# A change to a kernel

A Trainium2 kernel in Tile. Each change is traced through the code before it is run; then its result is given, and at the end why.

## The inputs

From the reference program:

~~~python
D_MODEL = 1024
BATCH = 1
SEQ = 1024
DEPTH = 2
GRID_W = 64
CTX_LEN = 256
N_EVEN = (DEPTH + 1) // 2
N_ODD = DEPTH // 2
EPS = 1e-6
ML_HEADS = 4
ML_DK = 64
ML_DV = 128
ML_CHUNK = 64
SC_WIDTH = D_MODEL // 2
CONV_K = 3
HYB_SIZES = (ML_HEADS * ML_DK, ML_HEADS * ML_DK, ML_HEADS * ML_DV, ML_HEADS * ML_DV, 4 * ML_HEADS, SC_WIDTH, SC_WIDTH, SC_WIDTH)
HYB_IN = sum(HYB_SIZES)
HYB_OUT = ML_HEADS * ML_DV + SC_WIDTH
ATT_HEADS = 16
KV_HEADS = 4
HEAD_DIM = 64
ATT_IN = (ATT_HEADS + 2 * KV_HEADS) * HEAD_DIM
Q_BLOCK = 128
ROPE_THETA = 10000.0
MLP_HIDDEN = 4 * D_MODEL
kernel_name = "hybrid_mlstm_conv_gqa_dit_trunk"
_drawn_inputs = setup_inputs
def setup_inputs(seed: int = 0) -> dict:
    key = jax.random.key(seed)
    ks = jax.random.split(key, 20)
    nrm = lambda k, shape, s: jax.random.normal(k, shape, jnp.float32) * s
    d = D_MODEL
    ig_b = nrm(ks[11], (N_EVEN, 2, ML_HEADS), 0.1)
    fg_b = jnp.linspace(3.0, 6.0, ML_HEADS, dtype=jnp.float32)[None, None, :] + nrm(ks[12], (N_EVEN, 2, ML_HEADS), 0.1)
    return {
        "x": nrm(ks[0], (BATCH, SEQ, d), 1.0),
        "c": nrm(ks[1], (BATCH, d), 1.0),
        "ctx": nrm(ks[2], (BATCH, CTX_LEN, d), 1.0),
        "c_ctx": nrm(ks[3], (d,), 1.0),
        "ada_w": nrm(ks[4], (DEPTH, d, 6 * d), d ** -0.5),
        "ada_b": nrm(ks[5], (DEPTH, 6 * d), 0.02),
        "norm1_g": 1.0 + nrm(ks[6], (DEPTH, d), 0.05),
        "norm2_g": 1.0 + nrm(ks[7], (DEPTH, d), 0.05),
        "mlp_w1": nrm(ks[8], (DEPTH, d, MLP_HIDDEN), d ** -0.5),
        "mlp_w2": nrm(ks[9], (DEPTH, MLP_HIDDEN, d), MLP_HIDDEN ** -0.5),
        "hyb_w_in": nrm(ks[10], (N_EVEN, d, HYB_IN), d ** -0.5),
        "hyb_gate_b": jnp.stack([ig_b, fg_b], axis=2).reshape(N_EVEN, 4 * ML_HEADS),
        "mlstm_norm_g": 1.0 + nrm(ks[13], (N_EVEN, ML_HEADS * ML_DV), 0.05),
        "conv_w": nrm(ks[14], (N_EVEN, CONV_K, SC_WIDTH), CONV_K ** -0.5),
        "hyb_w_out": nrm(ks[15], (N_EVEN, HYB_OUT, d), HYB_OUT ** -0.5),
        "att_w_in": nrm(ks[16], (N_ODD, d, ATT_IN), d ** -0.5),
        "q_norm_g": 1.0 + nrm(ks[17], (N_ODD, HEAD_DIM), 0.05),
        "k_norm_g": 1.0 + nrm(ks[18], (N_ODD, HEAD_DIM), 0.05),
        "att_w_out": nrm(ks[19], (N_ODD, ATT_HEADS * HEAD_DIM, d), (ATT_HEADS * HEAD_DIM) ** -0.5),
    }
def setup_inputs(seed=0):
    import zlib
    import numpy as np
    out = dict(_drawn_inputs(seed))
    spreads = {}
    factors = {'mlstm_norm_g': 6.503, 'q_norm_g': 8.0, 'k_norm_g': 8.0}
    for name, (base, spread) in spreads.items():
        noise = np.random.default_rng([zlib.crc32(name.encode()), seed]).standard_normal(out[name].shape)
        drawn = base * np.exp(spread * noise) if base else spread * noise
        out[name] = __import__('jax').numpy.asarray(drawn.astype(out[name].dtype))
    for name, factor in factors.items():
        out[name] = (out[name] * factor).astype(out[name].dtype)
    return out
~~~

## The kernel

This version passes the check below. Parts that the changes do not touch are left out, as marked.

~~~python
from contextlib import ExitStack
from functools import partial
import numpy as np
import concourse.bass as bass
import concourse.tile as tile
from concourse import mybir
from concourse.masks import make_identity
from concourse._compat import with_exitstack
F32 = mybir.dt.float32
F32R = mybir.dt.float32r
AF = mybir.ActivationFunctionType
ALU = mybir.AluOpType
AX = mybir.AxisListType
PSUM = bass.MemoryType.PSUM
DRAM = bass.MemoryType.DRAM
P = 128
D = 1024
SEQ = 1024
CTX = 256
KT = D // P
TBS = [(0, 512), (512, 512), (1024, 256)]
EPS = 1e-6
NEG = -1.0e30
HIDDEN = 4096
KEYS = SEQ + CTX
NTT = KEYS // P
def rope_tables():
    half = 32
# ... lines 29 to 38 left out
def trunk(ctx, tc, a, out):
    nc = tc.nc
    sp, act, dve, pool, pe = nc.sync, nc.scalar, nc.vector, nc.gpsimd, nc.tensor
    def opened(name, bufs=1, space=None, side=None):
        kw = {"space": space} if space is not None else {}
        if side is not None:
            kw["side"] = side
        return tc.tile_pool(name=name, bufs=bufs, reuse_waits="tile", **kw)
    const = ctx.enter_context(opened("const"))
    act_pool = ctx.enter_context(opened("act", 4))
    raw_pool = ctx.enter_context(opened("raw", 3))
    hl_pool = ctx.enter_context(opened("hl", 8))
    wctx = ExitStack()
    ctx.callback(wctx.close)
    hc_pool = wctx.enter_context(opened("hc", 2))
    dram = ctx.enter_context(opened("dram", 1, DRAM))
# ... lines 55 to 57 left out
    def psum():
        return ps_pool.tile([P, 512], F32, name="ps", tag="ps")
    ident = const.tile([P, P], F32, name="ident")
    make_identity(nc, ident)
    ones_f = const.tile([P, P], F32, name="ones_f")
# ... lines 63 to 71 left out
    def split(hi, lo, src, hi_eng=None, lo_eng=None):
        (hi_eng or act.copy)(out=hi, in_=src)
        (lo_eng or pool).tensor_tensor(out=lo, in0=src, in1=hi.bitcast(F32), op=ALU.subtract)
    def load_raw(src, shape):
        r = raw_pool.tile([P] + shape, F32, name="raw", tag="raw")
        sp.dma_start(out=r, in_=src)
        return r
    def load_split(src, shape, lo_eng=None, r=None):
        r = r or load_raw(src, shape)
        hi = hl_pool.tile([P] + shape, F32R, name="whi", tag="hl")
        lo = hl_pool.tile([P] + shape, F32R, name="wlo", tag="hl")
        split(hi, lo, r, lo_eng=lo_eng)
        return hi, lo
    def kt_view(w, c0, n):
        return w[:, c0:c0 + n].rearrange("(kt p) c -> p kt c", p=P)
# ... lines 87 to 91 left out
    sp.dma_start(out=rows1[0:8, :], in_=vec_rows(a["c"][0]))
    sp.dma_start(out=rows1[8:16, :], in_=vec_rows(a["c_ctx"]))
    sp.dma_start(out=rows1[16:64, :], in_=vec_rows(a["ada_b"][0]))
    sp.dma_start(out=rows1[64:72, :], in_=vec_rows(a["norm1_g"][0]))
    sp.dma_start(out=rows1[72:80, :], in_=vec_rows(a["norm1_g"][1]))
    sp.dma_start(out=rows1[80:88, :], in_=vec_rows(a["norm2_g"][0]))
    sp.dma_start(out=rows1[88:96, :], in_=vec_rows(a["norm2_g"][1]))
    sp.dma_start(out=rows1[96:108, :], in_=a["conv_w"][0].rearrange("k (r p) -> (k r) p", p=P))
    rows2 = pre_pool.tile([48, P], F32, name="rows2")
    sp.dma_start(out=rows2, in_=vec_rows(a["ada_b"][1]))
# ... lines 102 to 117 left out
    n1g = [cols[:, 48:56], cols[:, 56:64]]
    n2g = [cols[:, 64:72], cols[:, 72:80]]
    convw = cols[:, 80:92].rearrange("p (k i) -> p k i", k=3)
    pre.close()
    mod = [const.tile([P, 48, 2], F32, name=f"mod{l}") for l in range(2)]
    def ada_chunks(layer, chunks, tiles, rows_of):
        for ch in chunks:
# ... lines 125 to 139 left out
            dve.tensor_tensor(
                out=mod[layer][:, ch * 4:ch * 4 + 4, :],
                in0=tp[:, 0:8].rearrange("p (i w) -> p i w", w=2),
                in1=ada_bias[layer][:, ch * 4:ch * 4 + 4].unsqueeze(2).broadcast_to([P, 4, 2]),
                op=ALU.add,
            )
            yield
    bigs = [act_pool.tile([P, KT, 512], F32, name="ada", tag="act") for _ in range(4)]
    def quarters():
        big = bigs.pop(0)
        for q in range(4):
            yield big[:, q * 2:q * 2 + 2]
# ... lines 152 to 163 stand in the diff
                        accs.append(p.tile([P, 512], F32, name=f"aacc{w}", tag=f"aacc{w}"))
                    for k in range(2):
                        kt = q * 2 + k
                        c = cvec[:, kt, w:w + 1]
                        if kt == 0:
                            dve.tensor_scalar(out=accs[w], in0=r[:, k, :], scalar1=c, scalar2=None, op0=ALU.mult)
                        else:
                            dve.scalar_tensor_tensor(out=accs[w], in0=r[:, k, :], scalar=c, in1=accs[w], op0=ALU.mult, op1=ALU.add)
                yield
            for w in w_of(ch):
                tp = psum()
# ... lines 175 to 180 left out
    def step(it, n=1):
        for _ in range(n):
            if next(it, "end") == "end":
                return
    def norm_cols(layer, which, g):
        t = const.tile([P, 8, 2], F32, name=f"ng{layer}{which}")
        lo = 8 if which == 1 else 32
        n = 1 if (layer, which) == (1, 2) else 2
        dve.scalar_tensor_tensor(
            out=t[:, :, 0:n], in0=mod[layer][:, lo:lo + 8, 0:n], scalar=1.0,
            in1=g.unsqueeze(2).broadcast_to([P, 8, n]), op0=ALU.add, op1=ALU.mult)
        return t
    def new_xT(p, n=3):
        return [p.tile([P, KT, TBS[b][1]], F32, name=f"xT{b}") for b in range(n)]
    xs = ExitStack()
    x_pool = xs.enter_context(opened("x", 1, side="right"))
    xT = new_xT(x_pool)
    def load_x(tt, raw=False):
        src = a["x"][0][tt * P:(tt + 1) * P, :] if tt < 8 else a["ctx"][0][(tt - 8) * P:(tt - 7) * P, :]
        r = raw_pool.tile([P, D], F32, name="xr", tag="raw") if raw else hl_pool.tile([P, D], F32, name="xr", tag="hl")
        sp.dma_start(out=r, in_=src)
        b, off = tt // 4, (tt % 4) * P
        for half in range(2):
            tp = psum()
            for i in range(4):
                kt = half * 4 + i
                pe.transpose(tp[:, i * P:(i + 1) * P], r[:, kt * P:(kt + 1) * P], ident)
            eng = dve.tensor_copy if half else act.copy
            eng(out=xT[b][:, half * 4:half * 4 + 4, off:off + P], in_=tp.rearrange("p (i t) -> p i t", i=4))
    def new_h(b):
        n = TBS[b][1]
        if b < 2:
# ... lines 213 to 232 stand in the diff
        def stat(self):
            p, n = self.p, self.n
            ss = psum()
            pe.matmul(ss[:, 0:n], ones_r, self.hi, start=True, stop=False)
            pe.matmul(ss[:, 0:n], ones_r, self.lo, start=False, stop=True)
            self.rstd = self.keep([P, n], F32, name="rstd")
            act.activation(out=self.rstd, in_=ss[:, 0:n], func=AF.Ln, scale=1.0 / D, bias=eps_t)
            act.activation(out=self.rstd, in_=self.rstd, func=AF.Exp, scale=-0.5)
        def scaled(self, tiles):
            self.xn = [t[:, k, :] for t in tiles for k in range(4)]
            for kt, t in enumerate(self.xn):
                (dve if kt % 2 else pool).tensor_tensor(out=t, in0=self.xt[:, kt, :], in1=self.rstd, op=ALU.mult)
        def modulate(self, h):
            for kt in range(KT):
                hi, lo = h[0][:, kt, :], h[1][:, kt, :]
                ga, sh = self.g[:, kt, 0:1], self.shift[:, kt, 0:1]
                t = self.p.tile([P, self.n], F32, name="t", tag="t", bufs=2)
                if kt % 2:
                    dve.tensor_scalar(out=t, in0=self.xn[kt], scalar1=ga, scalar2=None, op0=ALU.mult)
                    act.activation(out=hi, in_=t, func=AF.Identity, bias=sh)
                    dve.scalar_tensor_tensor(out=lo, in0=t, scalar=sh, in1=hi.bitcast(F32), op0=ALU.add, op1=ALU.subtract)
                else:
                    act.activation(out=t, in_=self.xn[kt], func=AF.Identity, scale=ga, bias=sh)
                    split(hi, lo, t, lo_eng=dve)
        def apply(self):
# ... lines 258 to 264 stand in the diff
                    act.activation(out=hi[:, kt, :], in_=t, func=AF.Identity, bias=sh)
                    dve.scalar_tensor_tensor(out=lo[:, kt, :], in0=t, scalar=sh, in1=hi[:, kt, :].bitcast(F32), op0=ALU.add, op1=ALU.subtract)
                else:
                    pool.tensor_tensor(out=t, in0=self.xt[:, kt, :], in1=self.rstd, op=ALU.mult)
                    act.activation(out=t, in_=t, func=AF.Identity, scale=ga, bias=sh)
                    split(hi[:, kt, :], lo[:, kt, :], t, hi_eng=dve.tensor_copy if kt % 4 == 1 else None, lo_eng=dve)
            return hi, lo
    def mm3(ps, whi, wlo, hhi, hlo, start=True, stop=True, goes_on=False):
        pe.matmul(ps, whi, hhi, start=start, stop=False, skip_group_check=goes_on)
        pe.matmul(ps, whi, hlo, start=False, stop=False, skip_group_check=goes_on)
        pe.matmul(ps, wlo, hhi, start=False, stop=stop, skip_group_check=goes_on)
    def proj(ps, w, h, n):
        for kt in range(KT):
            mm3(ps[:, 0:n], w[0][:, kt, :], w[1][:, kt, :], h[0][:, kt, :], h[1][:, kt, :], kt == 0, kt == KT - 1)
    def add_gated(xT, b, m, ps, layer, gate):
        n, w = TBS[b][1], 0 if b < 2 else 1
        dve.scalar_tensor_tensor(
            out=xT[b][:, m, :], in0=ps[:, 0:n], scalar=mod[layer][:, gate * 8 + m, w:w + 1],
            in1=xT[b][:, m, :], op0=ALU.mult, op1=ALU.add)
# ... lines 284 to 286 left out
    nctx = ExitStack()
    np_ = nctx.enter_context(opened("nrm", 1, side="right"))
    s1 = mod[0][:, 0:8, :]
    norms = {}
    conv_w = lambda i: [load_split(kt_view(w_in, c0 + i * P, P), [KT, P], lo_eng=dve if i < 2 else None) for c0 in (2064, 2576, 1552)]
    def start(b, tts, keep=None):
        for tt in tts:
            load_x(tt, tt in (4, 5, 6))
        nb = Norm(np_, xT[b], b, None, s1, keep)
        norms[b] = nb
        for kt in range(KT):
            nb.square(kt, pool if b == 2 and kt % 2 == 0 else dve)
    def run_all(it):
        for _ in it:
# ... lines 301 to 307 left out
    norms[0].scaled([hc_pool.tile([P, 4, 512], F32, name="xn", tag="hc") for _ in range(2)])
    wc = conv_w(0)
    run_all(ada_chunks(0, (1, 3), quarters, np_rows))
    g1 = norms[0].g = norm_cols(0, 1, n1g[0])
# ... lines 312 to 358 left out
        norms[b].g = g1
        h[b] = norms[b].apply()
    def first(b, j):
        if (b, j) == (0, 0):
            normed(2)
            start(1, range(4, 8))
        if (b, j) == (2, 0):
            normed(1)
# ... lines 367 to 384 left out
    def park(b, layer):
        t = dram.tile([P, KT, TBS[b][1]], F32, name=f"park{layer}{b}")
        for q in range(4):
            sp.dma_start(out=t[:, 2 * q:2 * q + 2, :], in_=xT[b][:, 2 * q:2 * q + 2, :])
        return t
    def unpark(back, parked, b):
        for q in range(4):
            sp.dma_start(out=back[b][:, 2 * q:2 * q + 2, :], in_=parked[b][:, 2 * q:2 * q + 2, :])
    parked0 = [park(b, 0) for b in range(3)]
# ... lines 394 to 404 left out
    sp.dma_start(out=gbias, in_=a["hyb_gate_b"][0].unsqueeze(0).broadcast_to([P, 16]))
    mg = gt.tile([P, 512], F32, name="mg")
    sp.dma_start(out=mg, in_=a["mlstm_norm_g"][0].unsqueeze(0).broadcast_to([P, 512]))
    def tok_slice(tt):
        return tt // 4, (tt % 4) * P
    def load_cols(w, c0, n, lo_eng=None):
# ... lines 411 to 413 left out
        for kt in range(KT):
# ... lines 415 to 425 left out
    for half in (1, 0):
# ... lines 427 to 457 left out
        for f, src in ((0, ig_all), (1, fg_all)):
# ... lines 459 to 488 left out
        seq = gp([1, 2, 8, NTT], F32, name="seq")
# ... lines 490 to 534 left out
        sp.dma_start(out=u_d, in_=un)
        sp.dma_start(out=a_d, in_=av)
        yield
        gcp = psum()
        for k, src in enumerate((tg, wv, ev)):
# ... lines 540 to 543 left out
    for half in range(2):
# ... lines 545 to 578 left out
    mT.append(hc_pool.tile([P, 2, 4, 256], F32R, name="mT2", tag="hc"))
# ... lines 580 to 588 left out
        sp.dma_start(out=ub, in_=u_d[r0:r0 + 4, :].unsqueeze(0).broadcast_to([P, 4, P]))
# ... lines 590 to 601 left out
            kw = mw.tile([P, 4, 64], F32, name="kw", tag="kw", bufs=3)
# ... lines 603 to 609 left out
        first = tt not in kept
# ... lines 611 to 648 left out
        first = step == 0
# ... lines 650 to 679 left out
        sp.dma_start(out=gso, in_=gso_d[tt].rearrange("p (h v) -> p h v", h=4))
# ... lines 681 to 689 left out
    def turn(tt, ht):
# ... lines 691 to 695 left out
        hi, lo = mT[b][:, 0, :, off:off + P], mT[b][:, 1, :, off:off + P]
        split(hi, lo, tv, lo_eng=dve)
    def mlstm_out(b, m, py):
        n, ms = TBS[b][1], slice(m * P, (m + 1) * P)
        for i in range(4):
            mm3(py[:, 0:n], wm[i][0][:, ms], wm[i][1][:, ms], mT[b][:, 0, i, :], mT[b][:, 1, i, :], i == 0, i == 3)
# ... lines 702 to 704 left out
    sc, done, turned = {}, [], []
    nv = len(visits)
    BACK, FILL, NFILL, WHEN = 2, 19, 2, (1, 5)
    held = []
    for n in range(-3, nv + 3 + BACK):
# ... lines 710 to 720 left out
        if len(turned) > BACK or n > nv + 1 and turned:
            turn(*turned.pop(0))
        if done:
            r = done.pop(0)
            if r is not None:
                combine(*r)
                turned.append(r)
        if 0 <= n < nv:
            ub, _, aq, _ = sc.pop(n)
# ... lines 730 to 841 stand in the diff
            if p not in raws:
# ... lines 843 to 849 stand in the diff
                comb(s2, s1, a11, ALU.subtract)
                ss[p] = s1, s2
                v = s2
            elif i == 5:
                v = ss[p][0]
            elif i == 7:
                v = new()
                comb(v, a11, a21, ALU.subtract)
            elif i == 3:
                v = ss.pop(p)[1]
                comb(v, a12, v, ALU.subtract)
# ... lines 861 to 863 left out
        def products(p, i):
            if i in (1, 2, 5):
                bank = psum()
                if i == 1:
                    X[p] = bank
                elif i == 2:
                    Z[p] = bank
                else:
                    Z[p] = bank
# ... lines 873 to 885 stand in the diff
            act.activation(out=c, in_=c, func=AF.Square)
            return c
        def spill(p, i, t):
            sp.dma_start(out=hid_d[p // GROUP][i, :, p % GROUP, :], in_=t)
        def after(p, i):
            if i == 1:
                us[p, 1] = copied(X[p])
            elif i == 2:
                cs[p, 12] = squared(Z[p], us.pop((p, 1)))
            elif i == 6:
                us[p, 6] = copied(X[p])
            elif i == 5:
                us[p, 5] = copied(Z[p])
            elif i == 7:
                cs[p, 21] = squared(X[p], us.pop((p, 5)))
                spill(p, 2, cs[p, 21])
            elif i == 3:
                cs[p, 11] = squared(Z[p], us.pop((p, 6)))
                spill(p, 1, cs[p, 11])
            else:
# ... lines 906 to 912 stand in the diff
                comb(t2, b22, t1, ALU.subtract)
                spill(p, 6, t2)
                comb(b12, b22, b12, ALU.subtract)
                spill(p, 7, b12)
# ... lines 917 to 923 stand in the diff
        for n in range(LOOK):
            prep(*seq[n])
        late = []
        for n, (p, i) in enumerate(seq):
            if n + LOOK < len(seq):
                prep(*seq[n + LOOK])
            products(p, i)
            if n < len(early):
                late.append((p, i))
                if n + 1 == len(early):
                    begin()
                    for x in late:
                        after(*x)
            else:
# ... lines 938 to 944 stand in the diff
        new = lambda: sp_.tile([P, 512], F32, name="ssum", tag="ssum", bufs=10)
        def load(c):
            raws[c] = [act_pool.tile([P, GROUP, D], F32, name=f"w2{e}", tag="act") for e in "eo"]
            for q in range(GROUP):
                for e in range(2):
                    r0 = (2 * (c * GROUP + q) + e) * P
                    sp.dma_start(out=raws[c][e][:, q, :], in_=w2[r0:r0 + P, :])
        def prep(c, i, q):
            if c not in raws:
# ... lines 954 to 976 left out
            ts[c, i, q] = hl_pair(fetched[c, i, q // 2][:, q % 2], [512])
        X, Z = [None] * 4, [None] * 4
        GOES = {1: (0, 1), 2: (0, 1), 6: (0, 0), 5: (1, 0), 7: (1, 0), 3: (0, 0), 4: (1, 1)}
        def one(c, i, q, j):
            banks = X if i in (1, 6, 7, 4) else Z
            if q == 0 and FIRST[i]:
                banks[j] = psum()
            w, t, js = ws[c, i, q], ts[c, i, q], slice(j * P, (j + 1) * P)
            mm3(banks[j], w[:, 0, js], w[:, 1, js], t[:, 0], t[:, 1], FIRST[i] and q == 0, q == GROUP - 1, True)
# ... lines 986 to 991 stand in the diff
        for n, (c, i, q) in enumerate(items):
            if n + LOOK < len(items):
                prep(*items[n + LOOK])
            last = c == NPAIR // GROUP - 1
            if not (last and i == 4):
                for j in range(4):
                    one(c, i, q, j)
            elif q == GROUP - 1:
# ... lines 1000 to 1041 stand in the diff
        wv.extend(load_cols(a["att_w_in"][0], 1280, 256))
        for tt in (8, 9, 0, 1, 2, 3):
            pv = psum() if tt % 2 == 0 else pv
            half = pv[:, tt % 2 * 256:tt % 2 * 256 + 256]
            proj_tok(half, wv, h1, tt, 256)
            held.append((tt, half))
            if len(held) == LASTV:
                last()
        wk.extend(load_cols(a["att_w_in"][0], 1024, 256))
        for tt in (8, 9, 0, 1, 2, 3):
# ... lines 1052 to 1062 stand in the diff
    kst = [ap_.tile([P, 4, 2, TBS[b][1]], F32R, name=f"kst{b}") for b in range(3)]
    vst = ap_.tile([P, NTT * 4, 3, 64], F32R, name="vst")
    q_d = dram.tile([16, P, SEQ], F32, name="q_d")
    def score(k, qa_, nm, ps, pe, dve):
        i, qt, c = k // 12, k // 3 % 4, k % 3
        kv, n = i % 16 // 4, TBS[c][1]
        pe.matmul(ps[:, 0:n], qa_[:, qt * P:(qt + 1) * P], kst[c][:, kv, 0, :], start=True, stop=True)
        dve.tensor_reduce(out=nm[:, qt, c:c + 1], in_=ps[:, 0:n], axis=AX.X, op=ALU.max, negate=True)
    with opened("rope", 1, side="right") as rp:
        tab = hc_pool.tile([P, 2, 2, 8, 64], F32, name="tab", tag="hc")
        spill = hc_pool.tile([P, 4, 4, P], F32R, name="spill", tag="hc")
# ... lines 1074 to 1090 left out
        def heads(ps, tt, which):
            gq, rc, rs_ = gains[:, which], tab[:, which, 0], tab[:, which, 1]
            pv = ps[:, 0:256].rearrange("p (h d) -> p h d", h=4)
            if tt % 2:
                room = lambda i: rp.tile([P, 4, 64], F32, name="ef"[i], tag="ef"[i], bufs=2)
            else:
                room = lambda i: spill[:, 2 + i, tt // 2 % 2 * 2:tt // 2 % 2 * 2 + 2].rearrange("p a (b d) -> p (a b) d", b=2).bitcast(F32)
# ... lines 1098 to 1137 left out
        late = []
# ... lines 1139 to 1185 left out
        for keep in (2, 1, 0):
# ... lines 1187 to 1195 left out
        def __init__(self, engine):
            self.engine = engine
# ... lines 1198 to 1204 left out
    with opened("s", 3, PSUM) as scp, opened("st", 3, PSUM) as stp, opened("av", 2, PSUM) as avp, \
            opened("prob", 4, side="right") as bp, opened("sm", 4, side="right") as sm:
        blocks = [(b, hd) for b in range(2) for hd in range(16)]
        nb = len(blocks)
# ... lines 1209 to 1213 left out
            nms[i] = sm.tile([P, 4, 3], F32, name="nm", tag="nm")
# ... lines 1215 to 1234 left out
            pf = bp.tile([P, 512], F32, name="pf", tag="pf", bufs=PF)
            act_.activation(out=pf, in_=st, func=AF.Exp)
            pts[i, kt] = pf
        def part(i, kt):
            pf = pts[i, kt]
# ... lines 1240 to 1253 left out
        def finish(i):
            b, hd = blocks[i]
            if hd % 2 == 0:
                ofs[0] = ofs.get(0) or raw_pool.tile([P, 2, 512], F32, name="of", tag="raw")
            of, av = ofs[0], avs.pop(i)
            hs = slice((hd % 2) * 64, (hd % 2) * 64 + 64)
            act_.copy(out=of[hs, 0], in_=av[0:64])
            act_.activation(out=of[hs, 1], in_=av[64:128], func=AF.Ln)
            if hd % 2:
                act_.activation(out=of[:, 1], in_=of[:, 1], func=AF.Exp, scale=-1.0)
                outs.append((k + WAIT, i, of))
        def keep(i, of):
# ... lines 1266 to 1268 left out
        chunks = [(i, kt) for i in range(nb) for kt in range(NTT)]
# ... lines 1270 to 1272 left out
        PF, WAIT = 5, 3
        early = []
        qa[0], qa[1], nms[0] = ahead[:, 0], ahead[:, 1], nm0
        nms[1] = sm.tile([P, 4, 3], F32, name="nm", tag="nm")
# ... lines 1277 to 1307 left out
    ps_pool = ps_ctx.enter_context(opened("ps2", 8, PSUM))
    w_out = a["att_w_out"][0]
    lctx, rctx, x0ctx, x1ctx = ExitStack(), ExitStack(), ExitStack(), ExitStack()
    tbp = lctx.enter_context(opened("tb", 1))
    raw2 = lctx.enter_context(opened("raw2", 3))
    xT = [x1ctx.enter_context(opened("x1b", 1, side="right")).tile([P, KT, 512], F32, name="xT1")]
    np_ = rctx.enter_context(opened("nrm", 1, side="right"))
    xT.insert(0, x0ctx.enter_context(opened("x0b", 1, side="right")).tile([P, KT, 512], F32, name="xT0"))
    unpark(xT, parked1, 0)
    def att_out(b, m, py):
# ... lines 1318 to 1389 stand in the diff
    xT = new_xT(xctx.enter_context(opened("x3", 1)), 2)
    for b in (1, 0):
        unpark(xT, parked2, b)
    sp_ = sctx.enter_context(opened("fc2w", 1, side="right"))
    def put(b, kts=range(KT)):
        for tk in range(b * 4, b * 4 + 4):
            off = tok_slice(tk)[1]
            o = hl_pool.tile([P, 512], F32, name="part", tag="hl")
            tp = psum()
            for i in range(4):
                pe.transpose(tp[:, i * P:(i + 1) * P], xT[b][:, kts[i], off:off + P], ident)
# ... lines 1401 to 1409 stand in the diff
    fast_fc2(1, xT, sp_, hid_d, then)
    sctx.close()
    xctx.close()
    xs.close()
_INS = ['x', 'c', 'ctx', 'c_ctx', 'ada_w', 'ada_b', 'norm1_g', 'norm2_g', 'mlp_w1', 'mlp_w2', 'hyb_w_in', 'hyb_gate_b',
        'mlstm_norm_g', 'conv_w', 'hyb_w_out', 'att_w_in', 'q_norm_g', 'k_norm_g', 'att_w_out']
_OUTS = [((1, SEQ, D), "float32")]
def kernel(**inputs):
    import concourse.bacc as _bacc
# ... lines 1419 to 1421 left out
    arrays, args = {}, {}
    for name, v in [(n, inputs[n]) for n in _INS] + [("rope_c", cos), ("rope_s", sin)]:
        v = np.ascontiguousarray(v)
        arrays[f"in_{name}_dram"] = v
        args[name] = nc.dram_tensor(f"in_{name}_dram", v.shape, mybir.dt.from_np(v.dtype), kind="ExternalInput").ap()
# ... lines 1427 to 1432 left out
~~~

## The check

Each version is built for the chip and then run in the instruction-level simulator with its race detector on. The run must end, and the outputs must be finite and agree with the reference within bounds. A version can fail by a data race, a semaphore race, a deadlock, NaN or inf, wrong values, a read of memory that it has not written, or a refusal by the build. The simulator fills memory that was never written with NaN and refuses most reads of bytes that still belong to an earlier tile. Tile gives a tile its slot at its first write; tiles of one tag take their slots in the order in which the code first writes them, while other ready work may be reordered; a deadlock over slots is found when the kernel is built.

## Change 1, to the kernel above

~~~diff
--- before.py
+++ after.py
@@ -152,12 +152,12 @@
     def raws():
         while True:
             yield raw_pool.tile([P, 2, 512], F32, name="raw", tag="raw")
-    def ada_steps(p, layer, chunks, both):
+    def ada_steps(p, layer, chunks, both, raw_tile=None):
         w_of = lambda ch: (0, 1) if both(ch) else (0,)
         for ch in chunks:
             accs = []
             for q in range(4):
-                r = p.tile([P, 2, 512], F32, name="araw", tag="araw", bufs=2)
+                r = raw_tile() if raw_tile else p.tile([P, 2, 512], F32, name="araw", tag="araw", bufs=2)
                 sp.dma_start(out=r, in_=a["ada_w"][layer][q * 256:(q + 1) * 256, ch * 512:(ch + 1) * 512].rearrange("(kt p) c -> p kt c", p=P))
                 for w in w_of(ch):
                     if q == 0:
@@ -213,20 +213,21 @@
             return tuple(act_pool.tile([P, KT, n], F32R, name=f"h{b}{s}", tag="act") for s in "hl")
         return tuple(hc_pool.tile([P, KT, n], F32R, name=f"h{b}{s}", tag="hc") for s in "hl")
     class Norm:
-        def __init__(self, p, xt, b, g, shift, keep=None):
-            self.p, self.xt, self.b, self.g, self.shift = p, xt, b, g, shift
+        def __init__(self, p, xt, b, g, shift, keep=None, tbufs=2):
+            self.p, self.xt, self.b, self.g, self.shift, self.tbufs, self.done = p, xt, b, g, shift, tbufs, 0
             self.keep = keep or partial(p.tile, tag="rstd")
             self.n = TBS[b][1]
         def square(self, kt, add=dve):
             p, n = self.p, self.n
-            if kt == 0:
+            self.done += 1
+            if self.done == 1:
                 self.acc = p.tile([P, n], F32, name="acc", tag="acc")
                 act.activation(out=self.acc, in_=self.xt[:, kt, :], func=AF.Square)
             else:
                 sq = p.tile([P, n], F32, name="sq", tag="sq", bufs=2)
                 act.activation(out=sq, in_=self.xt[:, kt, :], func=AF.Square)
                 add.tensor_tensor(out=self.acc, in0=self.acc, in1=sq, op=ALU.add)
-            if kt == KT - 1:
+            if self.done == KT:
                 self.hi = p.tile([P, n], F32R, name="ahi", tag="ahi")
                 self.lo = p.tile([P, n], F32R, name="alo", tag="sq", bufs=2)
                 split(self.hi, self.lo, self.acc, hi_eng=dve.tensor_copy, lo_eng=dve)
@@ -258,7 +259,7 @@
             p, n, w = self.p, self.n, 0 if self.b < 2 else 1
             hi, lo = new_h(self.b)
             for kt in range(KT):
-                t = p.tile([P, n], F32, name="t", tag="t", bufs=2)
+                t = p.tile([P, n], F32, name="t", tag="t", bufs=self.tbufs)
                 ga, sh = self.g[:, kt, w:w + 1], self.shift[:, kt, w:w + 1]
                 if kt % 4 == 3:
                     dve.scalar_tensor_tensor(out=t, in0=self.xt[:, kt, :], scalar=ga, in1=self.rstd, op0=ALU.mult, op1=ALU.mult)
@@ -730,112 +731,23 @@
             done.append(outputs(*visits[n], ub, aq))
     assert not done and not turned
     ml.close()
-    x_pool = xs.enter_context(opened("x", 1, side="right"))
-    xT = new_xT(x_pool)
-    for b in range(3):
-        unpark(xT, parked0, b)
-    g2 = norm_cols(0, 2, n2g[0])
-    def project_out(p, bs, emit, xT, layer, g, h):
-        pend = None
-        for b in bs:
-            nb = Norm(p, xT[b], b, g, mod[layer][:, 24:32, :])
-            for m in range(KT):
-                py = held.pop(0) if held and b == 2 else psum()
-                if b < 2:
-                    emit(b, m, py)
-                add_gated(xT, b, m, py, layer, 2)
-                nb.square(m)
-                if m == WHEN[pend is not None and pend.b == 2] and pend is not None:
-                    pend.stat()
-                    h[pend.b] = pend.apply()
-            pend = nb
-        def finish():
-            pend.stat()
-            h[pend.b] = pend.apply()
-        return finish
-    def mlp(layer, h, xT, fp, head, last, first=lambda: None, extra=lambda: None, close=lambda: None, then=None, close_tail=lambda last: last(), done=lambda b: None):
-        w1, w2 = a["mlp_w1"][layer], a["mlp_w2"][layer]
-        nb, nm = len(h), HIDDEN // P
-        wa, wb, hid = {}, {}, {}
-        def fc1(m, b, quick=False):
-            n = TBS[b][1]
-            pf = psum()
-            proj(pf, wa[m], h[b], n)
-            s = fp.tile([P, n], F32, name="s", tag="s", bufs=2)
-            act.activation(out=s, in_=pf[:, 0:n], func=AF.Relu)
-            (dve if quick else pool).tensor_tensor(out=s, in0=s, in1=s, op=ALU.mult)
-            hid[m, b] = [fp.tile([P, n], F32R, name=f"s{x}", tag=f"s{x}", bufs=5) for x in "hl"]
-            split(*hid[m, b], s, lo_eng=dve)
-        def fc2(ms, b, then=lambda j: None):
-            n = TBS[b][1]
-            s_ = [hid.pop((m, b)) for m in ms]
-            for j in range(KT):
-                js = slice(j * P, (j + 1) * P)
-                py = psum()
-                for m, (shi, slo) in zip(ms, s_):
-                    mm3(py[:, 0:n], wb[m][0][:, js], wb[m][1][:, js], shi, slo, m == ms[0], m == ms[-1])
-                add_gated(xT, b, j, py, layer, 5)
-                then(j)
-        def get1(m, lo_eng=None):
-            wa[m] = load_split(kt_view(w1, m * P, P), [KT, P], lo_eng)
-        def get2(m, lo_eng=None):
-            wb[m] = load_split(w2[m * P:(m + 1) * P, :], [D], lo_eng)
-        get1(0)
-        get1(1)
-        get2(0, dve)
-        get2(1)
-        for b in head:
-            fc1(0, b, b == head[-1])
-            if b == head[0]:
-                first()
-            fc1(1, b, b == head[-1])
-            if b == head[-1]:
-                get1(2, dve)
-                fc1(2, head[0])
-            fc2((0, 1), b)
-        for m in range(2, nm - 1):
-            get2(m)
-            get1(m + 1)
-            for b in range(nb):
-                if (m, b) != (2, head[0]):
-                    fc1(m, b)
-                if m > 2:
-                    fc2((m - 1,), b)
-                if b < 2 or m % 8 == 3:
-                    extra()
-        get2(nm - 1)
-        close()
-        fc1(nm - 1, last[0], True)
-        for i, b in enumerate(last):
-            if i + 1 < nb:
-                fc1(nm - 1, last[i + 1], True)
-            after = then(b) if then else lambda j: None
-            def each(j):
-                after(j)
-                if j == 2 and i:
-                    done(last[i - 1])
-            fc2((nm - 2, nm - 1), b, each)
-        close_tail(partial(done, last[-1]))
     ORDER = (1, 2, 6, 5, 7, 3, 4)
     FIRST = {1: True, 2: True, 5: True, 6: False, 7: False, 3: False, 4: False}
     NPAIR = HIDDEN // P // 2
-    GROUP = 4
+    GROUP, CB, SB, UB = 4, 7, (3, 7), (3, 6)
     def comb(out, a_, b_, op, eng=None):
         (eng or dve).tensor_tensor(out=out, in0=a_, in1=b_, op=op)
     def hl_pair(src, n, lo_eng=None):
         w = hl_pool.tile([P, 2] + n, F32R, name="w", tag="hl")
         split(w[:, 0], w[:, 1], src, lo_eng=lo_eng or dve)
         return w
-    def fast_fc1(layer, tb, wp, raw_pools, hid_d, head, begin=lambda: None, extra=lambda: None):
+    def fast_fc1(layer, tb, wp, raw_tile, hid_d, head, begin=lambda: None, extra=lambda: None):
         w1 = a["mlp_w1"][layer]
         raws, ss, ws, X, Z, us, cs = {}, {}, {}, {}, {}, {}, {}
-        count = [0]
         def load(p):
             raws[p] = []
             for k in range(2):
-                rp = raw_pools[count[0] % len(raw_pools)]
-                count[0] += 1
-                r = rp.tile([P, 4, 256], F32, name="raw", tag="raw")
+                r = raw_tile([P, 4, 256])
                 sp.dma_start(out=r, in_=w1[k * 512:(k + 1) * 512, p * 256:(p + 1) * 256].rearrange("(kt p) c -> p kt c", p=P))
                 raws[p].append(r)
         def prep(p, i):
@@ -843,7 +755,7 @@
                 load(p)
             r0, r1 = raws[p]
             a11, a21, a12, a22 = r0[:, :, 0:P], r0[:, :, P:256], r1[:, :, 0:P], r1[:, :, P:256]
-            new = lambda: wp.tile([P, 4, P], F32, name="ssum", tag="ssum", bufs=4)
+            new = lambda: wp.tile([P, 4, P], F32, name="ssum", tag="ssum", bufs=SB[layer])
             if i == 6:
                 s1, s2 = new(), new()
                 comb(s1, a21, a22, ALU.add)
@@ -873,13 +785,13 @@
             bank = X[p] if i in (1, 6, 7, 4) else Z[p]
             w, t = ws.pop((p, i)), tb[i]
             for kt in range(4):
-                mm3(bank, w[:, 0, kt], w[:, 1, kt], t[:, 0, kt], t[:, 1, kt], FIRST[i] and kt == 0, kt == 3, True)
+                mm3(bank, w[:, 0, kt], w[:, 1, kt], t[0][:, kt], t[1][:, kt], FIRST[i] and kt == 0, kt == 3, True)
         def copied(bank):
-            u = wp.tile([P, 512], F32, name="u", tag="u", bufs=3)
+            u = wp.tile([P, 512], F32, name="u", tag="u", bufs=UB[layer])
             act.copy(out=u, in_=bank)
             return u
         def squared(bank, add=None):
-            c = wp.tile([P, 512], F32, name="c", tag="c", bufs=9)
+            c = wp.tile([P, 512], F32, name="c", tag="c", bufs=CB)
             if add is not None:
                 comb(c, bank, add, ALU.add)
             act.activation(out=c, in_=bank if add is None else c, func=AF.Relu)
@@ -906,7 +818,7 @@
                 b11, b12, b21 = (cs.pop((p, n)) for n in (11, 12, 21))
                 b22 = squared(X[p])
                 spill(p, 3, b22)
-                new = lambda: wp.tile([P, 512], F32, name="c", tag="c", bufs=9)
+                new = lambda: wp.tile([P, 512], F32, name="c", tag="c", bufs=CB)
                 t1, t2, t4 = new(), new(), new()
                 comb(t1, b12, b11, ALU.subtract)
                 spill(p, 5, t1)
@@ -917,7 +829,7 @@
                 comb(t4, b21, t2, ALU.subtract)
                 spill(p, 4, t4)
         early = [(p, i) for p in range(head) for i in (1, 2)]
-        seq = early + [(p, i) for p in range(head) for i in ORDER[2:]] + [(p, i) for p in range(head, NPAIR) for i in ORDER]
+        seq = early + [(p, i) for i in ORDER[2:] for p in range(head)] + [(p, i) for p in range(head, NPAIR) for i in ORDER]
         for p in range(head):
             load(p)
         LOOK = 3
@@ -938,7 +850,7 @@
                 after(p, i)
             if i == 4:
                 extra()
-    def fast_fc2(layer, xT, sp_, hid_d, then=lambda b, ks: None):
+    def fast_fc2(layer, xT, sp_, hid_d, then=lambda b, k: None):
         w2 = a["mlp_w2"][layer]
         raws, ss, ws, ts, fetched = {}, {}, {}, {}, {}
         items = [(c, i, q) for c in range(NPAIR // GROUP) for i in ORDER for q in range(GROUP)]
@@ -986,6 +898,8 @@
             if q == GROUP - 1:
                 half, b = GOES[i]
                 add_gated(xT, b, half * 4 + j, banks[j], layer, 5)
+                if c == NPAIR // GROUP - 1 and i in (2, 7, 3, 4):
+                    then(b, half * 4 + j)
         LOOK = 3
         for n in range(LOOK):
             prep(*items[n])
@@ -1000,42 +914,188 @@
                 for j in range(4):
                     for k in range(GROUP):
                         one(c, i, k, j)
-            if last and q == GROUP - 1:
-                if i == 2:
-                    then(1, range(0, 4))
-                elif i == 7:
-                    then(0, range(4, 8))
-                elif i == 3:
-                    then(0, range(0, 4))
-                elif i == 4:
-                    then(1, range(4, 8))
-    h = [None] * 3
-    fctx, nctx, actx = ExitStack(), ExitStack(), ExitStack()
-    fp = fctx.enter_context(opened("mlp", 1, side="right"))
+    class Blocks:
+        def __init__(self, p, g, shift):
+            self.p, self.g, self.shift, self.tb = p, g, shift, {}
+        def temp(self, p=None):
+            return (p or self.p).tile([P, 512], F32, name="t", tag="t", bufs=self.bufs if p is None else 10)
+        bufs = 4
+        def scaled(self, nb, kt, p=None):
+            t = self.temp(p)
+            dve.scalar_tensor_tensor(out=t, in0=nb.xt[:, kt, :], scalar=self.g[:, kt, 0:1], in1=nb.rstd, op0=ALU.mult, op1=ALU.mult)
+            return t
+        def moved(self, t, kt):
+            act.activation(out=t, in_=t, func=AF.Identity, bias=self.shift[:, kt, 0:1])
+        def put(self, i, k, t):
+            split(self.tb[i][0][:, k], self.tb[i][1][:, k], t, lo_eng=dve)
+        def pair(self, i, new):
+            t = new([P, 2, 4, 512])
+            self.tb[i] = t[:, 0], t[:, 1]
+        def first(self, nb, new):
+            for i in (1, 2):
+                self.pair(i, new)
+                for k in range(4):
+                    kt = (i - 1) * 4 + k
+                    t = self.scaled(nb, kt)
+                    self.moved(t, kt)
+                    self.put(i, k, t)
+        def second(self, nb, new, new2, room=None):
+            f = lambda ap: ap.bitcast(F32)
+            hi, lo = (f(x) for x in self.tb[1])
+            for i in (6, 5):
+                self.pair(i, new)
+            for i in (7, 3):
+                self.pair(i, new2)
+            late = []
+            def rest(k, t22, t2, t3):
+                comb(t2, t22, t2, ALU.subtract)
+                self.put(5, k, t2)
+                self.put(7, k, t3)
+                self.put(3, k, t22)
+            for k in range(4):
+                t12, t22 = self.scaled(nb, k, room), self.scaled(nb, k + 4, room)
+                self.moved(t12, k)
+                self.moved(t22, k + 4)
+                t3, t2 = t12, self.temp(room)
+                comb(t3, t22, t12, ALU.subtract)
+                comb(t2, t3, hi[:, k], ALU.add)
+                comb(t2, t2, lo[:, k], ALU.add)
+                self.put(6, k, t2)
+                late.append((k, t22, t2, t3))
+                if room is None:
+                    rest(*late.pop())
+            for x in late:
+                rest(*x)
+        def last(self, hi4, lo4, temp):
+            self.tb[4] = hi4, lo4
+            f = lambda ap: ap.bitcast(F32)
+            for k in range(4):
+                t, u = temp(), temp()
+                for o, x in ((t, 0), (u, 1)):
+                    comb(o, f(self.tb[2][x][:, k]), f(self.tb[6][x][:, k]), ALU.subtract)
+                comb(t, t, u, ALU.add)
+                self.put(4, k, t)
+    act_big = lambda shape: act_pool.tile(shape, F32R, name="tb", tag="act")
+    class Later:
+        def tile(self, *args, **kw):
+            return self.p.tile(*args, **kw)
+    class Raws:
+        def __init__(self, pools):
+            self.pools, self.n = pools, 0
+        def __call__(self, shape):
+            self.n += 1
+            return self.pools[self.n % len(self.pools)].tile(shape, F32, name="raw", tag="raw")
+    def x_of(ctx_, b):
+        return ctx_.enter_context(opened(f"x{b}", 1, side="right")).tile([P, KT, TBS[b][1]], F32, name=f"xT{b}")
+    x2ctx, x1ctx, nctx, x0ctx, lctx, actx = (ExitStack() for _ in range(6))
+    g2 = norm_cols(0, 2, n2g[0])
+    shift = mod[0][:, 24:32, :]
+    x2 = x_of(x2ctx, 2)
+    x1 = x_of(x1ctx, 1)
     np_ = nctx.enter_context(opened("nrm", 1, side="right"))
-    fin = project_out(np_, (2, 0, 1), mlstm_out, xT, 0, g2, h)
-    g1 = g2 = ada1 = None
-    norms, h1, parked1 = [None] * 3, [None] * 3, {}
-    def first0():
-        nonlocal ada1
-        fin()
-        nctx.close()
-        ada1 = ada_steps(actx.enter_context(opened("adp", 1, side="right")), 1, range(12), lambda ch: ch < 4)
-    def close0():
-        nonlocal np_, g1, g2
-        step(ada1, 1000)
-        actx.close()
-        g1 = norm_cols(1, 1, n1g[1])
-        g2 = norm_cols(1, 2, n2g[1])
-        np_ = nctx.enter_context(opened("nrm", 1, side="right"))
-    def then0(b):
-        norms[b] = Norm(np_, xT[b], b, g1, mod[1][:, 0:8, :])
-        return norms[b].square
+    xT = [x_of(x0ctx, 0), x1, x2]
+    for b in (2, 0, 1):
+        unpark(xT, parked0, b)
+    nbs = [Norm(np_, xT[b], b, g2, shift, tbufs=4) for b in range(3)]
+    blocks = Blocks(np_, g2, shift)
+    parked2 = {}
+    for b in (2, 0, 1):
+        for m in range(KT):
+            py = held.pop(0) if b == 2 else psum()
+            if b < 2:
+                mlstm_out(b, m, py)
+            add_gated(xT, b, m, py, 0, 2)
+            nbs[b].square(m)
+            if (b, m) == (0, 5):
+                nbs[2].stat()
+                h2 = nbs[2].apply()
+            if (b, m) == (1, 1):
+                nbs[0].stat()
+                blocks.first(nbs[0], act_big)
+                parked2[0] = park(0, 2)
+    nbs[1].stat()
+    x0ctx.close()
+    tbp = lctx.enter_context(opened("tb", 1))
+    raw2 = lctx.enter_context(opened("raw2", 2))
+    blocks.second(nbs[1], act_big, lambda shape: tbp.tile(shape, F32R, name="tb", tag="tb", bufs=2))
+    parked2[1] = park(1, 2)
+    nctx.close()
+    x1ctx.close()
+    raw_tile = Raws((raw_pool, raw2, raw_pool, raw2, raw_pool))
+    ada1 = ada_steps(actx.enter_context(opened("adp", 1, side="right")), 1, range(12), lambda ch: ch < 4, lambda: raw_tile([P, 2, 512]))
+    def ctx_mlp(layer, h, fp, extra):
+        w1, w2 = a["mlp_w1"][layer], a["mlp_w2"][layer]
+        n, nm = CTX, HIDDEN // P
+        wa, wb, hid = {}, {}, {}
+        zero = fp.tile([P, P], F32R, name="zero")
+        act.activation(out=zero, in_=ones_f, func=AF.Copy, scale=0.0)
+        sums = [psum() for _ in range(4)]
+        def get(w, src, shape):
+            r = raw_tile([P] + shape)
+            sp.dma_start(out=r, in_=src)
+            return load_split(None, shape, pool, r)
+        def get1(m):
+            wa[m] = get(w1, kt_view(w1, m * P, P), [KT, P])
+        def get2(m):
+            wb[m] = get(w2, w2[m * P:(m + 1) * P, :], [D])
+        def fc1(m):
+            pf = psum()
+            proj(pf, wa.pop(m), h, n)
+            s = fp.tile([P, n], F32, name="s", tag="s", bufs=2)
+            act.activation(out=s, in_=pf[:, 0:n], func=AF.Relu)
+            act.activation(out=s, in_=s, func=AF.Square)
+            hid[m] = [fp.tile([P, n], F32R, name=f"s{x}", tag=f"s{x}", bufs=4) for x in "hl"]
+            split(*hid[m], s, lo_eng=dve)
+        def fc2(m):
+            shi, slo = hid.pop(m)
+            w = wb.pop(m)
+            for j in range(KT):
+                js = slice(j * P, (j + 1) * P)
+                mm3(sums[j // 2][:, j % 2 * n:(j % 2 + 1) * n], w[0][:, js], w[1][:, js], shi, slo, False, m == nm - 1, True)
+        get1(0)
+        get1(1)
+        for s in sums:
+            pe.matmul(s, zero, h[0][:, 0:2, :].rearrange("p k t -> p (k t)"), start=True, stop=True)
+        for m in range(nm):
+            fc1(m)
+            get2(m)
+            if m:
+                fc2(m - 1)
+            if m + 2 < nm:
+                get1(m + 2)
+            extra(m)
+        fc2(nm - 1)
+        for j in range(KT):
+            add_gated(xT, 2, j, sums[j // 2][:, j % 2 * n:(j % 2 + 1) * n], layer, 5)
+    with opened("ctx", 1, side="right") as fp:
+        ctx_mlp(0, h2, fp, lambda m: step(ada1) if m < 20 else None)
+    hid_d = [dram.tile([8, P, GROUP, 512], F32, name=f"hid0{c}") for c in range(NPAIR // GROUP)]
+    wp = actx.enter_context(opened("fc1w", 1, side="right"))
+    blocks.last(*(hc_pool.tile([P, 4, 512], F32R, name="tb4", tag="hc") for _ in range(2)),
+                lambda: wp.tile([P, 512], F32, name="c", tag="c", bufs=CB))
+    fast_fc1(0, blocks.tb, wp, raw_tile, hid_d, 0, extra=lambda: step(ada1, 3))
+    step(ada1, 1000)
+    actx.close()
+    lctx.close()
+    g1 = norm_cols(1, 1, n1g[1])
+    g2 = norm_cols(1, 2, n2g[1])
+    x3ctx, sctx = ExitStack(), ExitStack()
+    xT = new_xT(x3ctx.enter_context(opened("x3", 1)), 2) + [x2]
+    for b in (1, 0):
+        unpark(xT, parked2, b)
+    sp_ = sctx.enter_context(opened("fc2w", 1, side="right"))
+    np_ = nctx.enter_context(opened("nrm", 1, side="right"))
+    norms = [Norm(np_, xT[b], b, g1, mod[1][:, 0:8, :]) for b in range(3)]
+    h1, parked1 = [None] * 3, {}
     def done0(b):
         norms[b].stat()
         h1[b] = norms[b].apply()
         if b < 2:
             parked1[b] = park(b, 1)
+    def then0(b, k):
+        norms[b].square(k)
+        if norms[b].done == KT and b == 0:
+            done0(0)
     wv, wk, held, held_k = [], [], [], {}
     LASTV = 3
     def first_values(last):
@@ -1052,11 +1112,16 @@
             pk = psum() if tt % 2 == 0 else pk
             held_k[tt] = pk[:, tt % 2 * 256:tt % 2 * 256 + 256]
             proj_tok(held_k[tt], wk, h1, tt, 256)
-    mlp(0, h, xT, fp, (0, 2, 1), (2, 0, 1), first0, lambda: step(ada1), close0, then0, first_values, done0)
+    for k in range(KT):
+        norms[2].square(k)
+    done0(2)
+    fast_fc2(0, xT, sp_, hid_d, then0)
+    first_values(partial(done0, 1))
     h = h1
     nctx.close()
-    fctx.close()
-    xs.close()
+    sctx.close()
+    x2ctx.close()
+    x3ctx.close()
     w_in = a["att_w_in"][0]
     at = ExitStack()
     ap_ = at.enter_context(opened("att", 1, side="right"))
@@ -1318,72 +1383,34 @@
         if (b, m) == (0, 4):
             unpark(xT, parked1, 1)
         proj(py, load_split(kt_view(w_out, m * P, P), [KT, P], dve if early else None, early.pop(0) if early else None), o_t[b], 512)
-    tb = {}
     shift = mod[1][:, 24:32, :]
-    def normed_of(nb, kt, t):
-        pool.tensor_tensor(out=t, in0=nb.xt[:, kt, :], in1=nb.rstd, op=ALU.mult)
-        act.activation(out=t, in_=t, func=AF.Identity, scale=g2[:, kt, 0:1], bias=shift[:, kt, 0:1])
-    def temp():
-        return np_.tile([P, 512], F32, name="t", tag="t", bufs=4)
-    def tokens0(nb):
-        for i in (1, 2):
-            tb[i] = act_pool.tile([P, 2, 4, 512], F32R, name=f"tb{i}", tag="act")
-            for k in range(4):
-                t = temp()
-                normed_of(nb, (i - 1) * 4 + k, t)
-                split(tb[i][:, 0, k], tb[i][:, 1, k], t, lo_eng=dve)
-    def tokens1(nb):
-        for i in (6, 5):
-            tb[i] = act_pool.tile([P, 2, 4, 512], F32R, name=f"tb{i}", tag="act")
-        for i in (7, 3):
-            tb[i] = tbp.tile([P, 2, 4, 512], F32R, name=f"tb{i}")
-        f = lambda ap: ap.bitcast(F32)
-        for k in range(4):
-            t12, t22, t1 = temp(), temp(), temp()
-            normed_of(nb, k, t12)
-            normed_of(nb, k + 4, t22)
-            comb(t1, t12, f(tb[1][:, 0, k]), ALU.subtract)
-            comb(t1, t1, f(tb[1][:, 1, k]), ALU.subtract)
-            comb(t12, t22, t12, ALU.subtract)
-            t2 = temp()
-            comb(t2, t22, t1, ALU.subtract)
-            for i, t in ((6, t2), (5, t1), (7, t12), (3, t22)):
-                split(tb[i][:, 0, k], tb[i][:, 1, k], t, lo_eng=dve)
-    def tokens4(p4, wp):
-        tb[4] = p4.tile([P, 2, 4, 512], F32R, name="tb4")
-        f = lambda ap: ap.bitcast(F32)
-        for k in range(4):
-            t, u = (wp.tile([P, 512], F32, name="c", tag="c", bufs=9) for _ in range(2))
-            comb(t, f(tb[2][:, 0, k]), f(tb[6][:, 0, k]), ALU.subtract)
-            comb(u, f(tb[2][:, 1, k]), f(tb[6][:, 1, k]), ALU.subtract)
-            comb(t, t, u, ALU.add)
-            split(tb[4][:, 0, k], tb[4][:, 1, k], t, lo_eng=dve)
     nbs = [Norm(np_, xT[b], b, g2, shift) for b in range(2)]
+    blocks = Blocks(np_, g2, shift)
+    parked2 = {}
     for b in range(2):
         for m in range(KT):
             py = psum()
             att_out(b, m, py)
             add_gated(xT, b, m, py, 1, 2)
             nbs[b].square(m)
-            if (b, m) == (1, 3):
+            if (b, m) == (1, 1):
                 nbs[0].stat()
-                tokens0(nbs[0])
-                parked2 = {0: park(0, 2)}
+                blocks.first(nbs[0], act_big)
+                parked2[0] = park(0, 3)
     hid_d = [dram.tile([8, P, GROUP, 512], F32, name=f"hid1{c}") for c in range(NPAIR // GROUP)]
-    actx = ExitStack()
-    class Later:
-        def tile(self, *args, **kw):
-            return self.p.tile(*args, **kw)
-    wp = Later()
     nbs[1].stat()
-    tokens1(nbs[1])
-    parked2[1] = park(1, 2)
     x0ctx.close()
+    with opened("room", 1, side="right") as room:
+        blocks.second(nbs[1], act_big, lambda shape: tbp.tile(shape, F32R, name="tb", tag="tb", bufs=2), room)
+    parked2[1] = park(1, 3)
     rctx.close()
     x1ctx.close()
+    actx = ExitStack()
     p4 = actx.enter_context(opened("tb4p", 1, side="right"))
-    wp.p = actx.enter_context(opened("fc1w", 1, side="right"))
-    fast_fc1(1, tb, wp, [raw_pool, raw2], hid_d, 3, begin=lambda: tokens4(p4, wp))
+    wp = actx.enter_context(opened("fc1w", 1, side="right"))
+    t4 = p4.tile([P, 2, 4, 512], F32R, name="tb4")
+    fast_fc1(1, blocks.tb, wp, Raws((raw_pool, raw2)), hid_d, 3,
+             begin=lambda: blocks.last(t4[:, 0], t4[:, 1], lambda: wp.tile([P, 512], F32, name="c", tag="c", bufs=CB)))
     actx.close()
     lctx.close()
     xctx, sctx = ExitStack(), ExitStack()
@@ -1401,9 +1428,10 @@
             (dve.tensor_copy if tk % 2 else act.copy)(out=o, in_=tp)
             sp.dma_start(out=out[0, tk * P:(tk + 1) * P, kts[0] * P:kts[0] * P + 512], in_=o)
     waiting = []
-    def then(b, ks):
-        waiting.append((b, ks))
-        if (b, ks[0]) in ((0, 0), (1, 4)):
+    def then(b, k):
+        if k % 4 == 3:
+            waiting.append((b, range(k - 3, k + 1)))
+        if (b, k) in ((0, 3), (1, 7)):
             for x in waiting:
                 put(*x)
             waiting.clear()
~~~

### Trace

1. Hunks in order.
- `ada_steps` takes an optional `raw_tile` in place of tag `araw`.
- `Norm` gains `tbufs` and a `done` counter, so squares may come in any kt order.
- `apply` uses `tbufs` for tag `t`.
- `project_out` and `mlp` go. `CB=7`, `SB=(3,7)`, `UB=(3,6)` set the bufs of `c`, `ssum`, `u`. `fast_fc1` takes `raw_tile`, and `tb[i]` becomes a hi/lo pair.
- `seq` for the head pairs becomes i outer, p inner.
- `fast_fc2` calls `then(b, k)` per column block.
- New: `Blocks`, `Raws`, `x_of`, `ctx_mlp`. Layer 0 now runs `fast_fc1`/`fast_fc2` for its tokens.
- Layer 1 uses `Blocks`, with a pool `room` (tag `t`, bufs 10), and `fast_fc1(1, ..., 3, begin=...)`.
- The final `then` gathers groups of four k.

2. `Norm.square`: `done` goes 1..8. At 1 `acc` is first written, at 8 `hi`/`lo` are made. For orders such as 4..7 then 0..3, `acc` is still started first. The sum does not depend on order beyond rounding, so this holds.

3. Is the algebra of `Blocks.second` the old one? Old: t1 = t12 - t11, tb6 = t22 - t1, tb5 = t1, tb7 = t22 - t12, tb3 = t22. New: `comb(t3, t22, t12, ALU.subtract)` gives t22 - t12, and adding `hi` and `lo` of tb[1] gives t22 - t12 + t11, which is tb6. In `rest`, `comb(t2, t22, t2, ALU.subtract)` gives t12 - t11, which is tb5; t3 goes to 7 and t22 to 3. `last` forms (hi2 - hi6) + (lo2 - lo6), as before. `scaled` then `moved` is x·g·rstd + shift. The values agree.

4. PSUM in `ctx_mlp`: `sums` holds 4 tiles, each 512 fp32, one bank. The matmul with `zero` and `start=True` covers all 512 columns (`h[0][:, 0:2, :]` is 2·256) and all 128 partitions, so every bit is set over zeros. Later `mm3(..., False, ...)` adds into halves of 256 columns. The Trainium skill's PSUM page says that two groups open in one bank × quadrant may not both use `first_mm`; here only the one zeroing matmul per bank does. `zero` is written by `act.activation(out=zero, in_=ones_f, func=AF.Copy, scale=0.0)` before it is read. `h2` is finite once `apply` has run at (0,5). Indices j // 2 = 0..3 and j % 2 are in range.

5. Slots for layer 0's act tag: `blocks.first` takes two at (1,1), `second` two more after the b=1 `mlstm_out` loop has last read `mT`. The old path took two and two at the same points. tb4 comes from `hc_pool`, where `[P, 4, 512]` is 8 KiB, the same as `mT2`'s 2·4·256·4 bytes; the `h2` tiles are last read in `ctx_mlp`'s final `fc1`, earlier in the code. No cycle.

6. Layer 0 `fast_fc1`, head 0, tag `c` with 7 slots. One pair in ORDER allocates 12, 21, 11, b22, t1, t2, t4: exactly seven. The next pair's 12 waits for one of these, whose readers are already in the code and need no later `c` tile. `u` at bufs 3: u1 freed at i=2, then u6 and u5 live. Both close.

7. `room`: each k makes t12, t22, t2, so four k make 12 tiles against 10 slots, while `rest` stands after the loop. At k=3 tile 11 (t22) has no slot. Can `rest(0, ...)` go ahead? It needs only k=0's tiles and first-writes tb5, tb7, tb3, of which tb5 follows tb6 in its tag and tb6 is written at k=0. It waits on nothing from k=3 and makes no `t` tile. Ready work may be reordered, so its completion frees three slots. No closed cycle appears, though the build must choose that order.

8. Layer 1 `fast_fc1`, head 3. `early` = (0,1),(0,2),(1,1),(1,2),(2,1),(2,2), then `[(p, i) for i in ORDER[2:] for p in range(head)]` gives 6,6,6, 5,5,5, 7,7,7, 3,3,3, 4,4,4.
- PSUM: X[0..2] and Z[0..2] are 6 banks. The Z of i=2 is consumed by `squared` before Z of i=5. Six live banks fit the 8 of `ps2`.
- `u`: us[p,6] three, us[p,5] three, six live: `UB[1]` = 6 fits.
- `ssum`: s1 and s2 for three pairs are six, plus one temporary: `SB[1]` = 7 fits by the printed lines.
- Raw: three pairs need 6 tiles of tag raw, and `raw_pool` 3 plus `raw2` 3, taken alternately, gives 6.

9. Same sequence, tag `c`, `bufs=CB` = 7. What is allocated, in order, after `begin`'s temporaries (which die within `last`)?
- i=2: `cs[p, 12] = squared(Z[p], ...)` for p=0,1,2: tiles 1, 2, 3.
- i=6 and i=5: only `u` tiles.
- i=7: `cs[p, 21] = squared(X[p], ...)`: tiles 4, 5, 6.
- i=3: `cs[p, 11] = squared(Z[p], ...)`: p=0 is tile 7, p=1 tile 8, p=2 tile 9.
Who releases one of the first seven? `b11, b12, b21 = (cs.pop((p, n)) ...)` stands in the i=4 branch only. 12 and 11 are read by `comb(t1, b12, b11, ALU.subtract)`, 12 also by `comb(b12, b22, b12, ...)`, and 21 by `comb(t4, b21, t2, ...)`. The spills at i=7 and i=3 are extra readers and end no lifetime.

10. Could i=4 of pair 0 run ahead, as `rest` can in step 7? Here it cannot. `b22 = squared(X[p])` is itself a tile of tag `c`, number 10, and t1, t2, t4 are 11 to 13. Tiles of one tag are first written in code order, so tile 10 comes after 8 and 9. Tile 8 needs a slot; each of the seven is held until reads that also write, or depend on, tiles 10 to 13. With all seven full, tile 10 would find no slot either. The cycle is closed on any schedule. The old order had p outer: at pair 0's i=4, three 12s plus 21, 11, b22, t1, t2, t4 made nine, equal to the old `bufs=9`. The new order needs nine live before any i=4 work, and the count was cut to 7.

11. Remaining places. `fast_fc2`'s `then(b, half * 4 + j)` fires at i=2 (b=1, 0..3), 7 (b=0, 4..7), 3 (b=0, 0..3), 4 (b=1, 4..7). `done0(0)` fires at block 0's eighth square. `first_values(partial(done0, 1))` comes after block 1's eighth square. The final `then` flushes at (0,3) and (1,7), each with two groups, as before. `parked2` is keyed 0 and 1 in both layers and refilled before use. `Raws` gives each caller at most 4 KiB per tile, the size of the earlier raw tiles.

12. Weighing: the `c` tag in layer 1's head is a certain slot cycle, found while the kernel is built. The `room` tag is only a possible stall. Value and race suspicions closed on the printed lines. A space refusal cannot be totalled from them and nothing points to one. The forecast is a deadlock over the slots of `c`.

Verdict before the run: it deadlocks (chance of passing: 6 in 100).

### Result

The version was refused by the build.

~~~text
ValueError: Not enough space for pool "raw2" with 8 kb per partition, max_allocated=0 in MemoryType.SB. There was 5.0625 kb per partition left
  Pool allocated at kernel.py:1019
  line 1458, in kernel: trunk(tc, args, outs[0])
~~~

## Trying a fix

Layer 0 opens `raw2` (2 slots x 4 KiB) while `x2` 8, `x1` 16 and `nrm` 18 KiB stand; 5.0625 remain. Its first user follows `x1ctx.close()`, so it can open there, keeping both slots. The anchor implies two further layer 1 overruns: `room` 20 into likely 17.06, and `tb4p` 16 plus `fc1w` 40 into 51.06. Also, step 10's `c` cycle comes from the i-outer `seq`; p-outer peaks at seven `c` tiles, and 4 `ssum` and 3 `u` are enough for it. Lastly `norms[1].acc` opens at i=2 and ends at i=4, but `norms[0].acc` starts at i=7 on one slot, its `sq` tiles blocking both `sq` slots. The repair supplies room, order and a second `acc` slot; `rest` runs one k late.

~~~diff
--- before.py
+++ after.py
@@ -217,4 +217,5 @@
             self.p, self.xt, self.b, self.g, self.shift, self.tbufs, self.done = p, xt, b, g, shift, tbufs, 0
             self.keep = keep or partial(p.tile, tag="rstd")
+            self.accs = 1
             self.n = TBS[b][1]
         def square(self, kt, add=dve):
@@ -222,5 +223,5 @@
             self.done += 1
             if self.done == 1:
-                self.acc = p.tile([P, n], F32, name="acc", tag="acc")
+                self.acc = p.tile([P, n], F32, name="acc", tag="acc", bufs=self.accs)
                 act.activation(out=self.acc, in_=self.xt[:, kt, :], func=AF.Square)
             else:
@@ -735,5 +736,5 @@
     FIRST = {1: True, 2: True, 5: True, 6: False, 7: False, 3: False, 4: False}
     NPAIR = HIDDEN // P // 2
-    GROUP, CB, SB, UB = 4, 7, (3, 7), (3, 6)
+    GROUP, CB, SB, UB = 4, 7, (3, 4), (3, 3)
     def comb(out, a_, b_, op, eng=None):
         (eng or dve).tensor_tensor(out=out, in0=a_, in1=b_, op=op)
@@ -830,5 +831,5 @@
                 spill(p, 4, t4)
         early = [(p, i) for p in range(head) for i in (1, 2)]
-        seq = early + [(p, i) for i in ORDER[2:] for p in range(head)] + [(p, i) for p in range(head, NPAIR) for i in ORDER]
+        seq = early + [(p, i) for p in range(head) for i in ORDER[2:]] + [(p, i) for p in range(head, NPAIR) for i in ORDER]
         for p in range(head):
             load(p)
@@ -919,5 +920,5 @@
             self.p, self.g, self.shift, self.tb = p, g, shift, {}
         def temp(self, p=None):
-            return (p or self.p).tile([P, 512], F32, name="t", tag="t", bufs=self.bufs if p is None else 10)
+            return (p or self.p).tile([P, 512], F32, name="t", tag="t", bufs=self.bufs if p is None else 8)
         bufs = 4
         def scaled(self, nb, kt, p=None):
@@ -963,6 +964,6 @@
                 self.put(6, k, t2)
                 late.append((k, t22, t2, t3))
-                if room is None:
-                    rest(*late.pop())
+                if room is None or len(late) > 1:
+                    rest(*late.pop(0))
             for x in late:
                 rest(*x)
@@ -1017,9 +1018,9 @@
     x0ctx.close()
     tbp = lctx.enter_context(opened("tb", 1))
-    raw2 = lctx.enter_context(opened("raw2", 2))
     blocks.second(nbs[1], act_big, lambda shape: tbp.tile(shape, F32R, name="tb", tag="tb", bufs=2))
     parked2[1] = park(1, 2)
     nctx.close()
     x1ctx.close()
+    raw2 = lctx.enter_context(opened("raw2", 2))
     raw_tile = Raws((raw_pool, raw2, raw_pool, raw2, raw_pool))
     ada1 = ada_steps(actx.enter_context(opened("adp", 1, side="right")), 1, range(12), lambda ch: ch < 4, lambda: raw_tile([P, 2, 512]))
@@ -1087,4 +1088,6 @@
     np_ = nctx.enter_context(opened("nrm", 1, side="right"))
     norms = [Norm(np_, xT[b], b, g1, mod[1][:, 0:8, :]) for b in range(3)]
+    for b in range(3):
+        norms[b].accs = 2
     h1, parked1 = [None] * 3, {}
     def done0(b):
~~~

Closing `nrm` and `x1` first leaves 39.06 KiB; `raw2` 8, `adp` likely 4 and `fc1w` 26 leave about 1. In layer 1 `room` takes 16 of 17.06, and `tb4p` with `fc1w` 44 of 51.06. Seven `c` slots are exactly enough, provided 11 is released before t2. The main risks are space: unseen tiles in `adp` or `fc2w`, where `ssum` 20 stands beside a 16 KiB `nrm` in 39.06, and races in left-out lines. Chance of passing: 57 in 100.

The patched version passed the check.

The run confirms that the build accepts the pools and the check passes; the patched version was not run on a chip. The patch cures the refusal, giving up the i-outer head order, two `room` slots and most of the delay of `rest`. The hunks for `room`, `seq`, `SB`, `UB` and `acc` were not tested alone. "17.06" and "51.06" both guess that left-out lines close `hc`; only the first says "likely".

## Why change 1 failed

The deciding rule comes from the message: a pool must fit in the space left beside the pools still open. Before the change layer 0 opened no `raw2`; only layer 1 did.

By the printed lines the first version holds two slot cycles as well; neither was run alone. Tiles of one tag are first written in code order, so a tile must not wait for a slot that is freed only by work which itself waits for that tile or for a later tile of the tag. Later work that waits for neither may be reordered ahead and free the slot. For `c`, the p-outer order frees a slot within each head pair. For `acc`, the two blocks' squares interleave, so two sums are open at once and need two slots.

On a chip. The build refuses this version, so no program exists and nothing reaches a chip.

On a chip. The build refuses this version, so no program exists and nothing reaches a chip.

The trace in hindsight. No step added up layer 0's pools. Step 5 looked only at slots of the act and hc tags, and step 12 said that a space refusal "cannot be totalled" and that "nothing points to one". The printed shapes give 198 KiB before `raw2`: 124 for `act`, `raw`, `hl` and `hc`, then `tb` 32, `x2` 8, `x1` 16 and `nrm` 18. The Trainium skill's SBUF page puts usable space at about 208 KiB, so `raw2` would leave 2048 bytes. `ident`, `ones_f`, the two `mod` tiles and two `norm_cols` results take 1920 bytes, and `ones_r`, the stationary operand of `stat`, at least 512 more: 2432.

The cycle over tag `c` in steps 9 and 10 holds by the printed lines but was not run, since the refusal came first. Step 8 passed the raised `SB` and `UB` by slot count and never by size.

Step 11 placed the calls of `then` rightly. It did not follow them into `Norm.square`, where `norms[0]` starts its sum while that of `norms[1]` is still open on one `acc` slot. Step 2 had looked at one block's order alone.

Step 11 also miscounts the flushes of the final `then`. The calls come as (1, 0..3), (0, 4..7), (0, 0..3), (1, 4..7), so the flush at (0, 3) puts three groups and the one at (1, 7) puts one. That is the same as before the change, so the slip hides no fault.

To carry over. When a change reorders the opening and closing of pools, add up every open pool at each new `opened` call, from tag shapes times bufs. Do this before tracing slot cycles, because a lack of space can refuse the build before any cycle shows. Then follow each callback to the tags that it writes.
